# Modulated transformer block with RWKV mixing, routed experts and two attention layers

A Trainium2 kernel in Tile, and a series of changes to it. Each change is traced through the code, then its result is given.

The kernel runs three sections over 256 tokens of width 1024: a gMLP and RWKV mixing section, a routed MoE over 32 experts, and two attention layers, each followed by a feed-forward part. PE forms the products in PSUM, many of them as three matmuls over high and low halves of the operands, and ACT and DVE evacuate them; POOL takes part of the combining in SBUF. Weights are staged by DMA through `staging`, which rotates the list `rings` and takes a tile from the pool that stood first. A generator chain, `mods`, computes the modulation columns `modc` in small steps that `fill` and `need` place between other work. Slots per tag and the tracked reads and writes of each tile order the engines.

## The inputs

The reference program's inputs, by name, type and shape:

~~~text
x: float32 [1, 256, 1024]
c: float32 [1, 1024]
ada_w: float32 [1, 1024, 6144]
ada_b: float32 [1, 6144]
norm1_g: float32 [1, 1024]
w_in: float32 [1, 1024, 2720]
gmlp_ln_w: float32 [1, 512]
gmlp_ln_b: float32 [1, 512]
gmlp_ws: float32 [1, 8, 128, 128]
gmlp_bs: float32 [1, 8, 128]
rwkv_mu: float32 [1, 1696]
rwkv_w0: float32 [1, 512]
rwkv_w2: float32 [1, 32, 512]
rwkv_a0: float32 [1, 512]
rwkv_a2: float32 [1, 32, 512]
rwkv_g2: float32 [1, 96, 512]
rwkv_k_k: float32 [1, 512]
rwkv_k_a: float32 [1, 512]
rwkv_r_k: float32 [1, 8, 64]
rwkv_gn_w: float32 [1, 512]
rwkv_gn_b: float32 [1, 512]
w_out: float32 [1, 1024, 1024]
norm2_g: float32 [1, 1024]
router_group_w: float32 [1, 1024, 4]
router_group_b: float32 [1, 4]
router_expert_w: float32 [1, 1024, 32]
router_expert_b: float32 [1, 32]
moe_w_gate: float32 [1, 32, 1024, 512]
moe_w_up: float32 [1, 32, 1024, 512]
moe_w_down: float32 [1, 32, 512, 1024]
final_norm_g: float32 [1024]
c_2: float32 [1, 1024]
w_mod_2: float32 [2, 1024, 6144]
b_mod_2: float32 [2, 6144]
g_mix_pre_2: float32 [2, 1024]
g_mix_post_2: float32 [2, 1024]
w_qkv_2: float32 [2, 1024, 3072]
w_o_2: float32 [2, 1024, 1024]
w_fg_2: float32 [1, 1024, 16]
b_fg_2: float32 [1, 16]
g_ffn_pre_2: float32 [2, 1024]
g_ffn_post_2: float32 [2, 1024]
w_ffn_gate_2: float32 [2, 1024, 2816]
w_ffn_up_2: float32 [2, 1024, 2816]
w_conv_2: float32 [2, 3, 2816]
b_conv_2: float32 [2, 2816]
w_ffn_down_2: float32 [2, 2816, 1024]
~~~

## The kernel

This version passes the check below. Parts that the changes do not touch are left out, as marked.

~~~python
import math
from contextlib import ExitStack
from functools import partial
from itertools import chain
import concourse.bass as bass
import concourse.tile as tile
from concourse import mybir
F32 = mybir.dt.float32
F32R = mybir.dt.float32r
BF16 = mybir.dt.bfloat16
I32 = mybir.dt.int32
AF = mybir.ActivationFunctionType
OP = mybir.AluOpType
PSUM = bass.MemoryType.PSUM
AX = mybir.AxisListType
D = 1024
S = 256
KT = 8
HD = 64
EPS = 1e-6
BIG = 6
FILL_A = (1, 1, 1, 6, 5)
FILL = (((0, 2, 2, 1, 2, 2, 2, 1), 6, (1, 1, 1, 0) * 4 + (1, 1, 0, 0, 0, 0), 0),
        ((0,) * 8, 6, (0,) * 22, 0))
def bcast_rows(ap, n=128):
    return bass.AP(tensor=ap.tensor, offset=ap.offset, ap=[[0, n]] + [list(x) for x in ap.ap])
def block(ctx, tc, A, out, dbg=None):
    nc = tc.nc
    PE, ACT, DVE, POOL, SP = nc.tensor, nc.scalar, nc.vector, nc.gpsimd, nc.sync
    const = ctx.enter_context(tc.tile_pool(name="const", bufs=1))
    ring = ctx.enter_context(tc.tile_pool(name="ring", bufs=6))
    rings = [ring]
    bigp = ctx.enter_context(tc.tile_pool(name="big", bufs=BIG))
    def big8(name, shape, dt=F32):
        return bigp.tile(shape, dt, name=name, tag="w")
    split = []
    psum = ctx.enter_context(tc.tile_pool(name="psum", bufs=4, space=PSUM))
    def dump(name, ap):
        if dbg is not None:
            dbg(nc, name, ap)
    def pmm():
        return psum.tile([128, 512], F32, tag="mm", name="pmm")
    def pacc():
        return psum.tile([128, 512], F32, tag="acc", name="pacc")
    jp = const.tile([128, 128], F32, name="jp")
    POOL.iota(jp, pattern=[[1, 128]], base=0, channel_multiplier=-1, allow_small_or_imprecise_dtypes=True)
    ident = const.tile([128, 128], F32, name="ident")
    DVE.tensor_scalar(ident, jp, 0.0, None, op0=OP.is_equal)
    ge = const.tile([128, 128], F32, name="ge")
    DVE.tensor_scalar(ge, jp, 0.0, None, op0=OP.is_ge)
    gt = const.tile([128, 128], F32, name="gt")
    DVE.tensor_scalar(gt, jp, 0.0, None, op0=OP.is_gt)
    sel = const.tile([128, 1], F32, name="sel")
# ... lines 54 to 56 left out
    R = {}
    rows = [const.tile([128, 128], F32, name=f"rows{i}") for i in range(2)]
# ... lines 59 to 61 left out
    def add_rows(key, src, q=ACT, t=1):
        n, w = src.shape
        r = nrow[t]
        R[key] = (t, r)
        nrow[t] += n
        q.dma_start(out=rows[t][r:r + n, 0:w], in_=src)
# ... lines 68 to 71 left out
    x_sb = const.tile([128, 2, D], F32, name="x_sb")
    for i in range(2):
        SP.dma_start(out=x_sb[:, i, :], in_=A["x"][0, 128 * i:128 * i + 128, :])
    brow = const.tile([128, 256], F32, name="brow")
# ... lines 76 to 92 left out
    colt = [const.tile([128, 128], F32, name=f"cols{i}") for i in range(2)]
    def turn_rows(t):
        p = pmm()
        PE.transpose(p[:, 0:128], rows[t], ident)
        DVE.tensor_copy(colt[t], p[:, 0:128])
    turn_rows(0)
    turn_rows(1)
    bcol = const.tile([128, 2, 128], F32, name="bcol")
# ... lines 101 to 103 left out
    DVE.tensor_copy(bcol, pb[:, 0:256].rearrange("p (a r) -> p a r", a=2))
    def colr(key, n, o=0):
        t, r = R[key]
        return colt[t][:, r + o:r + o + n]
    def col(key, i):
        return colr(key, 1, i)
    cst = const.tile([128, 2, KT, 32], F32, name="cst")
    DVE.tensor_copy(cst[:, 0], colr("c", 8)[:, :, None].to_broadcast([128, KT, 32]))
    csil = const.tile([128, 8], F32, name="csil")
    ACT.activation(csil, colr("c2", 8), AF.Silu)
    DVE.tensor_copy(cst[:, 1], csil[:, :, None].to_broadcast([128, KT, 32]))
    rw = const.tile([128, KT, 36], F32, name="rw")
    ACT.dma_start(out=rw[:, :, 0:4], in_=A["router_group_w"][0].rearrange("(k p) c -> p k c", p=128))
    ACT.dma_start(out=rw[:, :, 4:36], in_=A["router_expert_w"][0].rearrange("(k p) c -> p k c", p=128))
    rb = const.tile([128, 36], F32, name="rb")
    ACT.dma_start(out=rb[:, 0:4], in_=bcast_rows(A["router_group_b"][0]))
    ACT.dma_start(out=rb[:, 4:36], in_=bcast_rows(A["router_expert_b"][0]))
    io8 = const.tile([128, 8], F32, name="io8")
    POOL.iota(io8, pattern=[[1, 8]], base=0, channel_multiplier=0, allow_small_or_imprecise_dtypes=True)
    slot = const.tile([128, 64], F32, name="slot")
    POOL.iota(slot, pattern=[[1, 64]], base=-1000, channel_multiplier=0, allow_small_or_imprecise_dtypes=True)
    ones = const.tile([128, 128], F32, name="ones")
    POOL.memset(ones, 1.0)
    def staging(shape, name):
        rings.append(rings.pop(0))
        return rings[-1].tile(shape, F32, name=name, tag="w")
    def load_cols(w, c0, n):
        t = staging([128, 8, 256], "wcols")
        SP.dma_start(out=t[:, :, 0:n], in_=w.rearrange("(k p) c -> p k c", p=128)[:, :, c0:c0 + n])
        return t
    def load_rows(w, r0, n=2):
        t = staging([128, 2, 1024], "wrows")
        SP.dma_start(out=t[:, 0:n, :], in_=w[r0:r0 + 128 * n, :].rearrange("(k p) c -> p k c", p=128))
        return t
    def split_w(src):
        sh = list(src.shape)
        n = sh[1] * sh[2]
        hi, lo = (split[-1].tile([128, 1024], F32R, name="w" + t, tag=t)[:, 0:n].rearrange("p (a b) -> p a b", a=sh[1])
                  for t in ("hi", "lo"))
        ACT.activation(hi, src, AF.Copy)
        DVE.tensor_tensor(lo, src, hi.bitcast(F32), op=OP.subtract)
        return hi, lo
    gmp = ctx.enter_context(tc.tile_pool(name="gm", bufs=1))
    modc = const.tile([128, 18, 8], F32, name="modc")
    done = set()
    gv = [pmm]
    def modulation(w, which, m, r0):
        gm = gmp.tile([128, 4, 256], F32, name="gm")
        for q in range(4):
            wt = load_cols(w, 1024 * m + 256 * q, 256)
            pg = gv[-1]()
            for kt in range(KT):
                j = kt % 4
                PE.matmul(pg[32 * j:32 * j + 32, 0:256], cst[:, which, kt, :], wt[:, kt, :],
                          start=kt < 4, stop=kt >= 4)
            ACT.activation(gm[:, q, :], pg[:, 0:256], AF.Copy)
            if q < 3:
                yield
        p = gv[-1]()
        for q in range(4):
            for a in range(2):
                PE.matmul(p[:, 2 * q + a:2 * q + a + 1], gm[:, q, 128 * a:128 * a + 128], sel,
                          start=True, stop=True)
        j = (r0 // 4) + m
        DVE.tensor_tensor(modc[:, j, :].rearrange("p (q a) -> p q a", a=2), p[:, 0:8].rearrange("p (q a) -> p q a", a=2),
                          bcol[:, :, 4 * j:4 * j + 4].rearrange("p a q -> p q a"), op=OP.add)
        done.add(j)
        yield
    mods = chain(*([modulation(A["ada_w"][0], 0, m, 0) for m in (1, 0, 2, 4, 3, 5)]
                   + [modulation(A["w_mod_2"][ly], 1, m, 24 + 24 * ly) for ly in range(2) for m in (1, 0, 2, 4, 3, 5)]))
    def fill(n):
        for _ in range(n):
            next(mods, None)
    def need(*js):
        while not done.issuperset(js):
            next(mods)
    nrm = ctx.enter_context(tc.tile_pool(name="nrm", bufs=2))
    def rsqrt(v, name="rsq"):
        n = v.shape[1]
        sh = [v.shape[0], n]
        yt = nrm.tile([128, n], F32, name=name + "y", tag=f"rsy{n}")
        it = nrm.tile([128, n], I32, name=name + "i", tag=f"rsi{n}")
        ht = nrm.tile([128, n], F32, name=name + "h", tag=f"rsh{n}")
        tt = nrm.tile([128, n], F32, name=name + "t", tag=f"rst{n}")
        y, ii, h, t = (a[0:sh[0], :] for a in (yt, it, ht, tt))
        DVE.tensor_scalar(ii, v.bitcast(I32), 1, None, op0=OP.logical_shift_right)
        DVE.tensor_scalar(h, v, -0.5, None, op0=OP.mult)
        DVE.tensor_scalar(y.bitcast(I32), ii, -1.0, float(0x5F3759DF), op0=OP.mult, op1=OP.add)
        for _ in range(3):
            if n <= 2:
                for j in range(n):
                    c = slice(j, j + 1)
                    DVE.scalar_tensor_tensor(t[:, c], y[:, c], h[:, c], y[:, c], op0=OP.mult, op1=OP.mult)
                for j in range(n):
                    c = slice(j, j + 1)
                    DVE.scalar_tensor_tensor(y[:, c], t[:, c], 1.5, y[:, c], op0=OP.add, op1=OP.mult)
            else:
                DVE.tensor_tensor(t, y, y, op=OP.mult)
                DVE.tensor_tensor(t, t, h, op=OP.mult)
                DVE.scalar_tensor_tensor(y, t, 1.5, y, op0=OP.add, op1=OP.mult)
        return y
    LNEXP = "natural_log_exp_and_others"
    epsc = const.tile([128, 1], F32, name="epsc")
    POOL.memset(epsc, EPS)
    def act_set(name):
        tc.keep_in_program_order(ACT.preload_act_table_set(name))
    def square_sum(src, ss):
        j = nrm.tile([128, D], BF16, name="sqj", bufs=1)[:, 0:src.shape[1]]
        ACT.activation(j, src, AF.Square, accum_out=ss)
    def rstd(ss):
        h, y, t, r = (nrm.tile([128, 1], F32, name="rs" + n, bufs=4) for n in "hytr")
        DVE.tensor_scalar(h, ss, -0.5 / D, -0.5 * EPS, op0=OP.mult, op1=OP.add)
        ACT.activation(y, ss, AF.Ln, scale=1.0 / D, bias=epsc)
        ACT.activation(y, y, AF.Exp, scale=-0.5)
        DVE.scalar_tensor_tensor(t, y, h, y, op0=OP.mult, op1=OP.mult)
        DVE.scalar_tensor_tensor(r, t, 1.5, y, op0=OP.add, op1=OP.mult)
        return r
    def rstd_x():
        r = []
        for i in range(2):
            ss = nrm.tile([128, 1], F32, name="ssx", bufs=4)
            square_sum(x_sb[:, i, :], ss)
            r.append(rstd(ss))
        return r
    def norm_T(G, SH, hi, lo):
        dg = []
        for r in rstd_x():
            d = nrm.tile([128, 128], F32, name="dg")
            DVE.tensor_scalar(d, ident, r, None, op0=OP.mult)
            dg.append(d)
        for kt in range(KT):
            p = pmm()
            for i in range(2):
                PE.matmul(p[:, 128 * i:128 * i + 128], x_sb[:, i, 128 * kt:128 * kt + 128], dg[i], start=i == 0,
                          stop=i == 1, skip_group_check=True)
            ACT.activation(hi[:, kt, :], p[:, 0:256], AF.Identity, scale=G[:, kt:kt + 1], bias=SH[:, kt:kt + 1])
            f = nrm.tile([128, S], F32, name="hf")
            if kt % 2:
                ACT.activation(f, p[:, 0:256], AF.Identity, scale=G[:, kt:kt + 1], bias=SH[:, kt:kt + 1])
                POOL.tensor_tensor(lo[:, kt, :], f, hi[:, kt, :].bitcast(F32), op=OP.subtract)
            else:
                DVE.tensor_scalar(f, p[:, 0:256], G[:, kt:kt + 1], SH[:, kt:kt + 1], op0=OP.mult, op1=OP.add)
                DVE.tensor_tensor(lo[:, kt, :], f, hi[:, kt, :].bitcast(F32), op=OP.subtract)
    def mm3(p, a, b, first, last):
        PE.matmul(p, a[0], b[0], start=first, stop=False, skip_group_check=True)
        PE.matmul(p, a[0], b[1], start=False, stop=False, skip_group_check=True)
        PE.matmul(p, a[1], b[0], start=False, stop=last, skip_group_check=True)
    def bcast_cols(dst, c):
        for n in range(2):
            p = pmm()
            for a in range(4):
                PE.matmul(p[:, 128 * a:128 * a + 128], c[:, 4 * n + a:4 * n + a + 1].to_broadcast([128, 128]), ident,
                          start=a == 0, stop=a == 3, skip_group_check=True)
            ACT.activation(dst[:, 512 * n:512 * n + 512], p, AF.Copy)
    with ExitStack() as c1:
        pool = c1.enter_context(tc.tile_pool(name="blk1", bufs=1))
        split.append(c1.enter_context(tc.tile_pool(name="split1", bufs=2)))
        act_set(LNEXP)
        need(1)
        G1 = const.tile([128, 8], F32, name="G1")
# ... lines 264 to 271 left out
        def qf(name):
            return pool.tile([128, 1032], F32, name=name, tag="q", bufs=10)
        def qt(name):
            return qf(name)[:, 0:1024].rearrange("p (a b) -> p a b", a=4)
# ... lines 276 to 278 left out
        omu = pool.tile([128, 14], F32, name="omu")
        DVE.tensor_scalar(omu, colr("mu", 14), -1.0, 1.0, op0=OP.mult, op1=OP.add)
        oka = pool.tile([128, 4], F32, name="oka")
        DVE.tensor_scalar(oka, colr("k_a", 4), -1.0, 1.0, op0=OP.mult, op1=OP.add)
        tI = pool.tile([128, 128], I32, name="tI")
        sI = pool.tile([128, 128], I32, name="sI")
        POOL.iota(tI, pattern=[[0, 128]], base=0, channel_multiplier=1)
        POOL.iota(sI, pattern=[[1, 128]], base=0, channel_multiplier=0)
        off = pool.tile([128, 6, 128], F32, name="off")
        offT = pool.tile([128, 128], F32, name="offT")
        mq = pool.tile([128, 128], F32, name="mq")
# ... lines 290 to 299 left out
        mK = pool.tile([128, 2, 128], F32, name="mK")
        DVE.tensor_copy(mK[:, 0, :], gt)
        DVE.tensor_copy(mK[:, 1, :], ge)
        EH = math.exp(-0.5)
        cmx = pool.tile([128, 129], F32, name="cmx")
# ... lines 305 to 307 left out
        hsel = pool.tile([128, 4, 8], F32, name="hsel")
        DVE.memset(hsel, 0.0)
        bones = pool.tile([128, 128], F32, name="bones")
# ... lines 311 to 315 left out
        hselT = pool.tile([8, 4, 128], F32, name="hselT")
# ... lines 317 to 321 left out
        w2a = pool.tile([128, 512], F32, name="w2a", tag="tmp2", bufs=3)[0:33]
        ACT.dma_start(out=w2a[0:32, :], in_=A["rwkv_w2"][0])
        ACT.dma_start(out=w2a[32:33, :], in_=A["rwkv_w0"])
        a2t = pool.tile([128, 512], F32, name="a2t", tag="tmp2", bufs=3)[0:64]
        ACT.dma_start(out=a2t[32:64, :], in_=A["rwkv_a2"][0])
        g2t = pool.tile([128, 512], F32, name="g2t", tag="tmp2", bufs=3)[0:96]
        ACT.dma_start(out=g2t, in_=A["rwkv_g2"][0])
        def proj_T(c0, n, ms, sink):
            wt = load_cols(w_in, c0, n)
            b = 0
            for w in ms:
                hi, lo = split_w(wt[:, :, b:b + w])
                b += w
                p = pmm()
                for kt in range(KT):
                    mm3(p[0:w, 0:S], (hi[:, kt, :], lo[:, kt, :]), (hh[:, kt, :], hl[:, kt, :]),
                        kt == 0, kt == KT - 1)
                sink(p)
        def mix(dst, p, w, mi):
            ACT.activation(dst, p[0:w, 0:S], AF.Copy, scale=omu[0:w, mi:mi + 1])
            DVE.scalar_tensor_tensor(dst[:, 1:S], p[0:w, 0:S - 1], colr("mu", 1, mi)[0:w], dst[:, 1:S],
                                     op0=OP.mult, op1=OP.add)
        zl = pool.tile([64, S], F32, name="zl")
        zg = pool.tile([96, S], F32, name="zg")
        lor = [(zl, 64, 12), (zg, 96, 13)]
        proj_T(2560, 160, [64, 96], lambda p: mix(lor[0][0], p, *lor.pop(0)[1:]))
        twx = pool.tile([33, S], F32, name="twx")
# ... lines 349 to 376 left out
        lsc = pool.tile([128, 4], F32, name="lsc")
# ... lines 378 to 380 left out
        def three(dst, c0, mi):
            n = [0]
            def sink(p):
                mix(dst[:, n[0], :], p, 128, mi + n[0])
                n[0] += 1
            for c in range(2):
                proj_T(c0 + 256 * c, 256, [128, 128], sink)
        three(kT, 1536, 4)
        rn = pmm()
        for q in range(4):
            sq = pool.tile([128, S], F32, name="sq", tag="tmp1", bufs=3)
# ... lines 392 to 395 left out
        rv = pool.tile([128, 16], F32, name="rv")
# ... lines 397 to 401 left out
        rnT = pool.tile([8, S], F32, name="rnT")
        DVE.tensor_copy(rnT, p[0:8, 0:S])
        AR = b8("AR").rearrange("p (q c x) t -> p q c x t", q=4, c=2)
        Bt, Kt, km = qt("Bt"), qt("Kt"), qt("km")
        b8h = lambda n: b8(n).rearrange("p (h c) t -> p h (c t)", h=8)
        BP, KP = b8h("BP"), b8h("KP")
# ... lines 408 to 411 left out
        for q in range(4):
            p = pmm()
            PE.matmul(p[:, 0:S], hselT[:, q, :], rnT, start=True, stop=True)
            kk = pool.tile([128, S], F32, name="kk", tag="tmp1", bufs=3)
# ... lines 416 to 441 left out
        bsr = pool.tile([8, 128], F32, name="bsr")
# ... lines 443 to 469 left out
        for i in range(2):
            bst = pool.tile([128, 6], F32, name="bst", bufs=2)
            bag = pool.tile([128, 2], F32, name="bag", bufs=2)
            DVE.bn_stats(bst, vg[:, i, :])
            DVE.bn_aggr(bag, bst)
            lv = pool.tile([128, 1], F32, name="lv", bufs=2)
# ... lines 476 to 488 left out
        V = tok(qt("V"), 2)
# ... lines 490 to 494 left out
        BK = tok(qt("BK"), 2)
# ... lines 496 to 500 left out
        NT, RB, XT = b8("NT"), b8("RB"), b8("XT")
        pm = [pacc(), pacc()]
        py = [pacc(), pacc()]
        two = lambda m: m[:, None, :].to_broadcast([128, 2, 128])
        for q in range(4):
            fill(FILL_A[0])
            for e in range(2):
                h = 2 * q + e
# ... lines 509 to 518 left out
        for q in range(4):
            fill(FILL_A[1])
            for e in range(2):
                h = 2 * q + e
# ... lines 523 to 527 left out
                ma = pool.tile([128, 2, 2, 128], F32, name="ma", tag="tmp2", bufs=3)
                DVE.tensor_tensor(ma, p.rearrange("p (c x t) -> p c x t", c=2, x=2),
                                  mK[:, None, :, :].to_broadcast([128, 2, 2, 128]), op=OP.mult)
                for c in range(2):
                    o = slice(64 * h, 64 * h + 64)
                    PE.matmul(pm[c][:, o], ma[:, c, 0, :], V[:, c, o], start=h == 0, stop=h == 7, skip_group_check=True)
                    PE.matmul(py[c][:, o], ma[:, c, 1, :], V[:, c, o], start=h == 0, stop=h == 7, skip_group_check=True)
        rh, yb = tok(qt("rh"), 2), tok(qt("yb"), 2)
        for c in range(2):
            ACT.activation(rh[:, c, :], pm[c], AF.Copy)
            ACT.activation(yb[:, c, :], py[c], AF.Copy)
        gv.append(pacc)
        Y, W = b8("Y"), b8("W")
        G4 = [slice(4 * g, 4 * g + 4) for g in range(4)]
        v4 = lambda a: a.rearrange("p (c t) -> p c t", t=128)
        bc = lambda m: m[:, None, :].to_broadcast([128, 4, 128])
        def products(g, lhsT, rhs):
            p = pmm()
            for sl in range(4):
                PE.matmul(p[:, 128 * sl:128 * sl + 128], lhsT[:, 4 * g + sl, :],
                          rhs if len(rhs.shape) == 2 else rhs[:, 4 * g + sl, :], start=sl == 0, stop=sl == 3,
                          skip_group_check=True)
            return v4(p)
        def turned(g, src):
            p = pmm()
            for sl in range(4):
                PE.transpose(p[:, 128 * sl:128 * sl + 128], src[:, 4 * g + sl, :], ident)
            return v4(p)
        for g in range(4):
            ACT.activation(Y[:, G4[g]], turned(g, XT), AF.Copy)
        for l in range(1, 6):
            fill(FILL_A[2])
            for g in range(4):
                DVE.tensor_tensor(W[:, G4[g]], products(g, NT, Y), bc(off[:, l, :]), op=OP.mult)
# ... lines 562 to 576 left out
            DVE.tensor_copy(XT[0:64, 8 * g:8 * g + 8, 64:128], v3(p[0:64]))
        yh = b8r("yh")
        yl = b8r("yl")
        op = []
        w_out = []
        def project_out(kt):
            p = pmm()
            for i in range(2):
                src = ug if kt < 4 else yb
                PE.transpose(p[:, 128 * i:128 * i + 128], src[:, i, 128 * (kt % 4):128 * (kt % 4) + 128], ident)
            if kt < 4:
                ACT.activation(yh[:, kt, :], p[:, 0:S], AF.Copy)
                DVE.tensor_tensor(yl[:, kt, :], p[:, 0:S], yh[:, kt, :].bitcast(F32), op=OP.subtract)
            else:
                q = kt - 4
                yf = pool.tile([128, S], F32, name="yf", tag="tmp1", bufs=3)
                DVE.scalar_tensor_tensor(yf, p[:, 0:S], col("gn_w", q), gT[:, q, :], op0=OP.mult, op1=OP.mult)
                DVE.tensor_tensor(yf, yf, Xg[:, q, :], op=OP.add)
                ACT.activation(yh[:, kt, :], yf, AF.Copy)
                DVE.tensor_tensor(yl[:, kt, :], yf, yh[:, kt, :].bitcast(F32), op=OP.subtract)
            if kt % 2 == 0:
                w_out.append(load_rows(A["w_out"][0], 128 * kt))
            hi, lo = split_w(w_out[-1][:, kt % 2:kt % 2 + 1, :])
            for i in range(2):
                ts = slice(128 * i, 128 * i + 128)
                for n in range(2):
                    ns = slice(512 * n, 512 * n + 512)
                    mm3(op[i][n], (yh[:, kt, ts], yl[:, kt, ts]), (hi[:, 0, ns], lo[:, 0, ns]), kt == 0, kt == 7)
        U = tok(qt("U"), 2)
        st = pool.tile([128, 8, 64], F32, name="st")
        POOL.memset(st, 0.0)
        ysq2 = tok(qt("ysq"), 16)
        for c in range(2):
# ... lines 610 to 616 left out
            for h in range(8):
                o = slice(64 * h, 64 * h + 64)
                PE.matmul(p[:, o], XT[:, 8 * c + h, :], rh[:, c, o], start=h == 0, stop=h == 7, skip_group_check=True)
            ACT.activation(U[:, c, :], p, AF.Copy)
            if c == 0:
                p = pmm()
                for q in range(4):
                    for e in range(2):
                        o = slice(128 * q + 64 * e, 128 * q + 64 * e + 64)
                        r = p[E2[e], 64 * q:64 * q + 64]
                        PE.matmul(r, BK[:, 1, o], V[:, 0, o], start=q == 0, stop=False, skip_group_check=True)
                        PE.matmul(r, BK[:, 0, o], U[:, 0, o], start=False, stop=True, skip_group_check=True)
                for e in range(2):
                    DVE.tensor_tensor(st[E2[e], e::2, :], v3(p[E2[e], 0:256]),
                                      lsc[E2[e], :, None].to_broadcast([64, 4, 64]), op=OP.mult)
            p = pmm()
            for h in range(8):
                o = slice(64 * h, 64 * h + 64)
                PE.matmul(p[:, o], RB[:, 8 * c + h, :], U[:, c, o], start=h == 0, stop=c == 0 and h == 7, skip_group_check=True)
            if c:
                for h in range(8):
                    PE.matmul(p[:, 64 * h:64 * h + 64], AR[:, h // 2, 1, 1, :], st[:, h, :], start=False, stop=h == 7,
                              skip_group_check=True)
            DVE.tensor_tensor(yb[:, c, :], p, yb[:, c, :], op=OP.add)
        for i in range(2):
            y3 = yb[:, i, :].rearrange("p (h v) -> p h v", v=64)
            s1 = pool.tile([128, 8], F32, name="s1", bufs=2)
# ... lines 644 to 648 left out
            s2 = pool.tile([128, 8], F32, name="s2", bufs=2)
            DVE.tensor_reduce(s2, ysq, axis=AX.X, op=OP.add)
            DVE.tensor_scalar(s2, s2, 1.0 / 64, 64e-5, op0=OP.mult, op1=OP.add)
            ry = rsqrt(s2, "gn")
            DVE.tensor_tensor(y3, y3, ry[:, :, None].to_broadcast([128, 8, 64]), op=OP.mult)
        dump("yb", yb)
        fill(FILL_A[3])
        gv.pop()
        op += [[pacc() for _ in range(2)] for _ in range(2)]
        for kt in range(4):
            project_out(kt)
        fill(FILL_A[4])
        need(2)
        ga = tok(qt("ga"), 2)
        bcast_cols(ga.rearrange("p a b -> p (a b)"), modc[:, 2, :])
        need(4)
        need(3)
        for kt in range(4, KT):
            project_out(kt)
        for i in range(2):
            for n in range(2):
# ... lines 670 to 673 left out
    with ExitStack() as c2:
        pool = c2.enter_context(tc.tile_pool(name="blk2", bufs=1))
        G2 = pool.tile([128, 8], F32, name="G2")
        DVE.scalar_tensor_tensor(G2, modc[:, 4, :], 1.0, colr("n2g", 8), op0=OP.add, op1=OP.mult)
        big = lambda n: pool.tile([128, D], F32, name=n, tag="big", bufs=2)
        S2 = modc[:, 3, :]
# ... lines 680 to 685 left out
        xT = pool.tile([128, KT, S], F32, name="xT", tag="xg", bufs=2)
# ... lines 687 to 699 left out
        r = rstd_x()
        need(5)
        ga2 = big("ga2")
        bcast_cols(ga2, modc[:, 5, :])
        need(6, 7)
        L = pool.tile([128, 2, 36], F32, name="L")
        for i in range(2):
            DVE.scalar_tensor_tensor(L[:, i, :], pl[:, 64 * i:64 * i + 36], r[i], rb, op0=OP.mult, op1=OP.add)
        t8 = lambda n, k=8: pool.tile([128, 2, k], F32, name="r_" + n)
        bb = lambda a, k: a.to_broadcast([128, 2, k])
        def first_max(v, k, n):
            m = t8(n + "m", 1)
            DVE.tensor_reduce(m, v, axis=AX.X, op=OP.max)
            c = t8(n + "c", k)
            DVE.tensor_tensor(c, v, bb(m, k), op=OP.is_equal)
            DVE.scalar_tensor_tensor(c, c, -64.0, io8[:, None, 0:k].to_broadcast([128, 2, k]), op0=OP.mult, op1=OP.add)
            f = t8(n + "f", 1)
            DVE.tensor_reduce(f, c, axis=AX.X, op=OP.min)
            o = t8(n + "o", k)
            DVE.tensor_tensor(o, c, bb(f, k), op=OP.is_equal)
            return m, o
# ... lines 721 to 727 left out
        pr = pool.tile([128, 2, 8, 4], F32, name="pr")
# ... lines 729 to 749 left out
        M = pool.tile([128, 2, 32], F32, name="M")
        Wt = pool.tile([128, 2, 32], F32, name="Wt")
# ... lines 752 to 757 left out
        PE.matmul(p[:, 0:32], gt, M[:, 0, :], start=True, stop=True, skip_group_check=True)
        PE.matmul(p[:, 32:64], ones, M[:, 0, :], start=False, stop=False, skip_group_check=True)
        PE.matmul(p[:, 32:64], gt, M[:, 1, :], start=False, stop=True, skip_group_check=True)
        pc = pmm()
        PE.matmul(pc[:, 0:32], ones, M[:, 0, :], start=True, stop=False)
        PE.matmul(pc[:, 0:32], ones, M[:, 1, :], start=False, stop=True)
        most = pool.tile([128, 1], F32, name="most")
        DVE.tensor_reduce(most, pc[:, 0:32], axis=AX.X, op=OP.max)
        mosti = pool.tile([128, 1], I32, name="mosti")
        DVE.tensor_copy(mosti, most)
        pos = pool.tile([128, 2, 32], F32, name="pos")
# ... lines 769 to 771 left out
        xh = pool.tile([128, 2, D], F32R, name="xh")
        xl = pool.tile([128, 2, D], F32R, name="xl")
        for i in range(2):
            ACT.activation(xh[:, i, :], x_sb[:, i, :], AF.Copy, scale=r[i])
            xf = pool.tile([128, D], F32, name="xf", tag=("oh", "ol")[i])
            ACT.activation(xf, x_sb[:, i, :], AF.Copy, scale=r[i])
            POOL.tensor_tensor(xl[:, i, :], xf, xh[:, i, :].bitcast(F32), op=OP.subtract)
        wg, wu, wd = A["moe_w_gate"][0], A["moe_w_up"][0], A["moe_w_down"][0]
        rings[:] = [bigp] * BIG + [ring] * 6
        later = iter([f for q2 in range(16) for f in
                      [partial(load_cols, w[2 * q2 + a], 256 * n, 256) for w in (wg, wu) for n in range(2) for a in range(2)]
                      + [partial(load_rows, wd[2 * q2 + a], 256 * f2) for f2 in range(2) for a in range(2)]])
        ahead = [next(later)() for _ in range(6 + BIG)]
        def staged_moe():
            t = next(later, None)
            if t:
                ahead.append(t())
            return ahead.pop(0)
        def crowded():
            tmp = lambda n, shape, tag, b, dt=F32: pool.tile(shape, dt, name=n, tag=tag, bufs=b)
# ... lines 792 to 800 left out
            with tc.If(n_most > 64):
                with tc.tile_pool(name="over", bufs=1) as op_, tc.For_i(0, 32) as e:
                    pe_ = op_.tile([128, 2, 1], F32, name="pe_")
                    we_ = op_.tile([128, 2, 1], F32, name="we_")
# ... lines 805 to 818 left out
                    wo = op_.tile([128, 2, 1], F32, name="wo")
                    for b in range(2):
                        bs = slice(128 * b, 128 * b + 128)
                        p = pmm()
                        for i in range(2):
# ... lines 824 to 857 left out
        for quad in range(8):
            D4 = pool.tile([128, 2, 4, 64], F32R, name="D4", bufs=2)
# ... lines 860 to 862 left out
            xg = pool.tile([128, KT, 256], F32, name="xg", bufs=2)
# ... lines 864 to 875 left out
            for pr_ in range(2):
# ... lines 877 to 882 left out
                DT = pool.tile([128, S], F32R, name="DT", bufs=2)
# ... lines 884 to 887 left out
                wsl = pool.tile([128, 1], F32, name="wsl", bufs=2)
# ... lines 889 to 891 left out
                for w in (wg, wu):
                    p = pmm()
                    for n in range(2):
                        wt = [staged_moe() for e in es]
                        for kt in range(KT):
                            for a in range(2):
                                PE.matmul(p[64 * a:64 * a + 64, 256 * n:256 * n + 256], xg[:, kt, lc(es[a])], wt[a][:, kt, :],
                                          start=n == 0 and kt == 0, stop=kt == KT - 1, skip_group_check=True)
                    pgu.append(p)
                ac = pool.tile([128, 512], F32, name="ac", bufs=2)
                ACT.activation(ac, pgu[0], AF.Silu)
# ... lines 903 to 908 left out
                hT = pool.tile([128, 4, 128], F32, name="hT", bufs=2)
# ... lines 910 to 920 left out
                oh = pool.tile([128, D], F32R, name="oh", bufs=1)
                ol = pool.tile([128, D], F32R, name="ol", bufs=1)
                for n in range(2):
                    ns = slice(512 * n, 512 * n + 512)
                    yf = pool.tile([128, 512], F32, name="yg", bufs=2)
                    DVE.scalar_tensor_tensor(yf, pd[n], wsl, ga2[:, ns], op0=OP.mult, op1=OP.mult)
# ... lines 927 to 929 left out
                for n in range(2):
                    ns = slice(512 * n, 512 * n + 512)
                    for i in range(2):
                        PE.matmul(yp[i][n], DT[:, 128 * i:128 * i + 128], oh[:, ns], start=first, stop=False,
                                  skip_group_check=True)
                        PE.matmul(yp[i][n], DT[:, 128 * i:128 * i + 128], ol[:, ns], start=False, stop=last,
                                  skip_group_check=True)
            if quad == 1:
                crowded()
        for i in range(2):
            for n in range(2):
                ns = slice(512 * n, 512 * n + 512)
                DVE.tensor_tensor(x_sb[:, i, ns], yp[i][n], x_sb[:, i, ns], op=OP.add)
        rings[:] = [ring]
        fnb = big("fnb")
        bcast_cols(fnb, colr("fng", 8))
        dump("x2", x_sb)
        r = rstd_x()
# ... lines 948 to 950 left out
    with ExitStack() as c3:
        pool = c3.enter_context(tc.tile_pool(name="blk3", bufs=1))
        split.append(c3.enter_context(tc.tile_pool(name="split3", bufs=4)))
        lt = pool.tile([128, 128], F32, name="lt")
        DVE.tensor_scalar(lt, jp, 0.0, None, op0=OP.is_lt)
        cmask = pool.tile([128, 384], F32, name="cmask")
# ... lines 957 to 959 left out
        kz = [pool.tile([128, 2, S], F32, name=f"kz{i}") for i in range(2)]
        for t in kz:
            POOL.memset(t, 0.0)
        E2 = [slice(0, 64), slice(64, 128)]
        diag = lambda a: a.rearrange("p (b t) -> p b t", b=3)[:, 0:3:2, :]
        gt2 = gt[:, None, :].to_broadcast([128, 2, 128])
        def act_stationary(rows_of, lh, acc):
            for k2 in range(4):
                wt = rows_of(k2)
                for a in range(2):
                    kt = 2 * k2 + a
                    hi, lo = split_w(wt[:, a:a + 1, :])
                    for i in range(2):
                        ts = slice(128 * i, 128 * i + 128)
                        for n in range(2):
                            ns = slice(512 * n, 512 * n + 512)
                            mm3(acc[i][n], (lh[0][:, kt, ts], lh[1][:, kt, ts]), (hi[:, 0, ns], lo[:, 0, ns]),
                                kt == 0, kt == 7)
        def post(acc, gb):
            t = big8("pt", [128, 2, D])
            for i in range(2):
                s2 = nrm.tile([128, 2], F32, name="ss2", bufs=4)
                for n in range(2):
                    ns = slice(512 * n, 512 * n + 512)
                    square_sum(acc[i][n], s2[:, n:n + 1])
                    DVE.tensor_tensor(t[:, i, ns], acc[i][n], gb[:, ns], op=OP.mult)
                ss = nrm.tile([128, 1], F32, name="ssx", bufs=4)
                DVE.tensor_tensor(ss, s2[:, 0:1], s2[:, 1:2], op=OP.add)
                DVE.scalar_tensor_tensor(x_sb[:, i, :], t[:, i, :], rstd(ss), x_sb[:, i, :], op0=OP.mult, op1=OP.add)
        for ly in range(2):
            md = lambda m: modc[:, 6 + 6 * ly + m, :]
            wq = A["w_qkv_2"][ly]
            need(6 + 6 * ly, 7 + 6 * ly)
            crow = pool.tile([128, 128], F32, name="crow", bufs=2)
            DVE.memset(crow, 0.0)
            ACT.dma_start(out=crow[0:66, :], in_=A["w_conv_2"][ly].rearrange("k (n p) -> (k n) p", p=128))
            ACT.dma_start(out=crow[66:88, :], in_=A["b_conv_2"][ly].rearrange("(n p) -> n p", p=128))
            cc = pool.tile([128, 128], F32, name="cc", bufs=2)
# ... lines 998 to 1000 left out
            gc = pool.tile([128, 4, 8], F32, name="gc", bufs=2)
            DVE.scalar_tensor_tensor(gc[:, 0, :], md(1), 1.0, colr("mpre", 8, 8 * ly), op0=OP.add, op1=OP.mult)
            gb = [pool.tile([128, D], F32, name=f"gb{i}", bufs=1) for i in range(2)]
# ... lines 1004 to 1012 left out
            if ly == 1:
                wf = pool.tile([128, KT, 16], F32, name="wf")
                ACT.dma_start(out=wf, in_=A["w_fg_2"][0].rearrange("(k p) c -> p k c", p=128))
                wfh = pool.tile([128, KT, 16], F32R, name="wfh")
                wfl = pool.tile([128, KT, 16], F32R, name="wfl")
# ... lines 1018 to 1022 left out
                lf = pool.tile([16, S], F32, name="lf")
                la = pool.tile([16, S], F32, name="la")
# ... lines 1025 to 1030 left out
                lft = pool.tile([128, 2, 16], F32, name="lft")
# ... lines 1032 to 1035 left out
                cum = pool.tile([128, 2, 16], F32, name="cum")
# ... lines 1037 to 1041 left out
                ncT = pool.tile([128, S], F32, name="ncT")
# ... lines 1043 to 1049 left out
            wide = lambda n, b: pool.tile([128, 384], F32, name=n, bufs=b)
            staged = {}
            def project(pq):
                if pq % 2 == 0:
                    staged["q"] = load_cols(wq, 128 * pq, 256)
                    staged["k"] = load_cols(wq, 1024 + 128 * pq, 256)
                o = slice(128 * (pq % 2), 128 * (pq % 2) + 128)
                mv = pool.tile([128, S], F32, name="mv", bufs=2)
                for n in "qk":
                    hi, lo = split_w(staged[n][:, :, o])
                    p = pmm()
                    for kt in range(KT):
                        mm3(p[:, 0:S], (hi[:, kt, :], lo[:, kt, :]), (hh[:, kt, :], hl[:, kt, :]), kt == 0, kt == KT - 1)
                    if (n == "q") == (ly == 0):
                        ACT.activation(mv, p[:, 0:S], AF.Copy, scale=HD ** -0.5)
                    else:
                        for e in range(2):
                            ACT.activation(kz[pq % 2][E2[e], e, :], p[E2[e], 0:S], AF.Copy)
                return kz[pq % 2], mv
            def stick_scores(pq, z1, mv):
                pz = [pacc(), pacc()]
                for e in range(2):
# ... lines 1072 to 1084 left out
            def stick_weights(lb, lm):
                at = [wide("at", 2) for _ in range(2)]
                for e in range(2):
                    pa = pacc()
                    PE.matmul(pa[:, 0:384], lt, lm[e], start=True, stop=False, skip_group_check=True)
                    PE.matmul(pa[:, 128:256], ones, lm[e][:, 256:384], start=False, stop=True, skip_group_check=True)
                    DVE.tensor_tensor(lb[e], pa[:, 0:384], lb[e], op=OP.add)
                    ACT.activation(at[e], lb[e], AF.Exp)
                    DVE.tensor_tensor(diag(at[e]), diag(at[e]), gt2, op=OP.mult)
                return at
            T2 = [slice(0, 128), slice(128, 384)]
            cm2 = [cmask[:, 256:384], cmask[:, 128:384]]
            def forget_scores(pq, z1, mv):
                pz = [pacc(), pacc()]
                for e in range(2):
                    PE.matmul(pz[e][:, 0:128], z1[:, e, 0:128], mv[:, 0:128], start=True, stop=False, skip_group_check=True)
                    PE.matmul(pz[e][:, 128:384], z1[:, e, 128:256], mv, start=False, stop=False, skip_group_check=True)
                    sl = ident[:, 2 * pq + e:2 * pq + e + 1].to_broadcast([128, 128])
                    PE.matmul(pz[e][:, 0:128], sl, ncT[:, 0:128], start=False, stop=True, skip_group_check=True)
                    PE.matmul(pz[e][:, 128:384], sl, ncT, start=False, stop=True, skip_group_check=True)
                lg, pp = ([wide(n, 4) for _ in range(2)] for n in ("lb", "lm"))
                for e in range(2):
                    h = 2 * pq + e
                    nm = pool.tile([128, 2], F32, name="nm", bufs=4)
                    sm = pool.tile([128, 2], F32, name="sm", bufs=4)
# ... lines 1110 to 1119 left out
            def forget_weights(pp):
                at = [wide("at", 2) for _ in range(2)]
                for e in range(2):
                    pa = pacc()
                    for b in range(3):
                        PE.transpose(pa[:, 128 * b:128 * b + 128], pp[e][:, 128 * b:128 * b + 128], ident)
                    ACT.activation(at[e], pa[:, 0:384], AF.Copy)
                return at
            scores, weights = ((stick_scores, stick_weights), (forget_scores, forget_weights))[ly]
            sc = scores(0, *project(0))
            nxt = project(1)
            for pq in range(8):
                cur = sc
                if pq < 7:
                    sc = scores(pq + 1, *nxt)
                at = weights(*cur)
                if pq < 6:
                    nxt = project(pq + 2)
                po = pmm()
                for e in range(2):
                    hs = slice(64 * (2 * pq + e), 64 * (2 * pq + e) + 64)
                    PE.matmul(po[E2[e], 0:256], vs[:, 0, hs], at[e][:, 0:256], start=True, stop=False, skip_group_check=True)
                    PE.matmul(po[E2[e], 128:256], vs[:, 1, hs], at[e][:, 256:384], start=False, stop=True,
                              skip_group_check=True)
                ACT.activation(oh[:, pq, :], po[:, 0:S], AF.Copy)
                DVE.tensor_tensor(ol[:, pq, :], po[:, 0:S], oh[:, pq, :].bitcast(F32), op=OP.subtract)
                fill(FILL[ly][0][pq])
            need(8 + 6 * ly)
            DVE.tensor_tensor(gc[:, 2, :], md(2), colr("mpost", 8, 8 * ly), op=OP.mult)
            bcast_cols(gb[0], gc[:, 2, :])
            acc = [[pacc() for _ in range(2)] for _ in range(2)]
            act_stationary(lambda k: load_rows(A["w_o_2"][ly], 256 * k), (oh, ol), acc)
            fill(FILL[ly][1])
            post(acc, gb[0])
            dump(f"xa{ly}", x_sb)
            hh, hl = hT2("hh"), hT2("hl")
            need(10 + 6 * ly, 9 + 6 * ly)
            DVE.scalar_tensor_tensor(gc[:, 1, :], md(4), 1.0, colr("fpre", 8, 8 * ly), op0=OP.add, op1=OP.mult)
            norm_T(gc[:, 1, :], md(3), hh, hl)
            need(11 + 6 * ly)
            DVE.tensor_tensor(gc[:, 3, :], md(5), colr("fpost", 8, 8 * ly), op=OP.mult)
            bcast_cols(gb[1], gc[:, 3, :])
            acc = [[pacc() for _ in range(2)] for _ in range(2)]
            late = []
            def down(f, wt, ah, al):
                hi, lo = split_w(wt)
                for i in range(2):
                    ts = slice(128 * i, 128 * i + 128)
                    for n in range(2):
                        ns = slice(512 * n, 512 * n + 512)
                        mm3(acc[i][n], (ah[:, ts], al[:, ts]), (hi[:, 0, ns], lo[:, 0, ns]), f == 0, f == 21)
            for f2 in range(11):
                wgt = load_cols(A["w_ffn_gate_2"][ly], 256 * f2, 256)
                wut = load_cols(A["w_ffn_up_2"][ly], 256 * f2, 256)
                wdt = load_rows(A["w_ffn_down_2"][ly], 256 * f2)
                for b in range(2):
                    f = 2 * f2 + b
                    o = slice(128 * b, 128 * b + 128)
                    pgu = []
                    for wt in (wgt, wut):
                        p = pmm()
                        hi, lo = split_w(wt[:, :, o])
                        for kt in range(KT):
                            mm3(p[:, 0:S], (hi[:, kt, :], lo[:, kt, :]), (hh[:, kt, :], hl[:, kt, :]), kt == 0, kt == KT - 1)
                        pgu.append(p)
                    g, u = pgu
                    cv = pool.tile([128, S], F32, name="cv", bufs=3)
# ... lines 1187 to 1193 left out
                    ah = pool.tile([128, S], F32R, name="ah", bufs=3)
                    al = pool.tile([128, S], F32R, name="al", bufs=3)
                    ACT.activation(ah, cv, AF.Copy)
                    DVE.tensor_tensor(al, cv, ah.bitcast(F32), op=OP.subtract)
                    if late:
                        down(*late.pop())
                    late.append((f, wdt[:, b:b + 1, :], ah, al))
                    fill(FILL[ly][2][f])
            down(*late.pop())
            fill(FILL[ly][3])
            post(acc, gb[1])
            dump(f"xf{ly}", x_sb)
        for i in range(2):
            SP.dma_start(out=out[0, 128 * i:128 * i + 128, :], in_=x_sb[:, i, :])
_INS = ['x', 'c', 'ada_w', 'ada_b', 'norm1_g', 'w_in', 'gmlp_ln_w', 'gmlp_ln_b', 'gmlp_ws', 'gmlp_bs', 'rwkv_mu',
# ... lines 1209 to 1213 left out
def kernel(**inputs):
# ... lines 1215 to 1217 left out
    from concourse.bass_utils import run_bass_kernel_spmd as _run
    nc = _bacc.Bacc("TRN2", target_bir_lowering=False, num_devices=1)
    arrays, aps = {}, {}
    for name in _INS:
        a = _np.ascontiguousarray(inputs[name])
        arrays[f"in_{name}_dram"] = a
        aps[name] = nc.dram_tensor(f"in_{name}_dram", a.shape, mybir.dt.from_np(a.dtype), kind="ExternalInput").ap()
    out = nc.dram_tensor("out_0_dram", (1, S, D), F32, kind="ExternalOutput").ap()
    with _tile.TileContext(nc) as tc, ExitStack() as ctx:
        block(ctx, tc, aps, out)
    r = _run(nc, [arrays], core_ids=[0])
    return r.results[0]["out_0_dram"]
~~~

## The check

Each version is built for the chip and then run in the instruction-level simulator with its race detector on. The run must end, and the outputs must be finite and agree with the reference within bounds. A version can fail by a data race (a PSUM bank conflict among them), a semaphore race, a deadlock, NaN or inf, wrong values, a read of memory that it has not written, or a refusal by the build. The simulator fills memory that was never written with NaN and refuses most reads of bytes that still belong to an earlier tile. Tile gives a tile its slot at its first write; tiles of one tag take their slots in the order in which the code first writes them, while other ready work may be reordered; a deadlock over slots is found when the kernel is built.

## Change 1, to the kernel above

~~~diff
--- before.py
+++ after.py
@@ -19,7 +19,7 @@
 HD = 64
 EPS = 1e-6
 BIG = 6
-FILL_A = (1, 1, 1, 6, 5)
+FILL_A = (1, 1, 1, 8)
 FILL = (((0, 2, 2, 1, 2, 2, 2, 1), 6, (1, 1, 1, 0) * 4 + (1, 1, 0, 0, 0, 0), 0),
         ((0,) * 8, 6, (0,) * 22, 0))
 def bcast_rows(ap, n=128):
@@ -146,12 +146,11 @@
     gmp = ctx.enter_context(tc.tile_pool(name="gm", bufs=1))
     modc = const.tile([128, 18, 8], F32, name="modc")
     done = set()
-    gv = [pmm]
     def modulation(w, which, m, r0):
         gm = gmp.tile([128, 4, 256], F32, name="gm")
         for q in range(4):
             wt = load_cols(w, 1024 * m + 256 * q, 256)
-            pg = gv[-1]()
+            pg = pmm()
             for kt in range(KT):
                 j = kt % 4
                 PE.matmul(pg[32 * j:32 * j + 32, 0:256], cst[:, which, kt, :], wt[:, kt, :],
@@ -159,7 +158,7 @@
             ACT.activation(gm[:, q, :], pg[:, 0:256], AF.Copy)
             if q < 3:
                 yield
-        p = gv[-1]()
+        p = pmm()
         for q in range(4):
             for a in range(2):
                 PE.matmul(p[:, 2 * q + a:2 * q + a + 1], gm[:, q, 128 * a:128 * a + 128], sel,
@@ -536,7 +535,6 @@
         for c in range(2):
             ACT.activation(rh[:, c, :], pm[c], AF.Copy)
             ACT.activation(yb[:, c, :], py[c], AF.Copy)
-        gv.append(pacc)
         Y, W = b8("Y"), b8("W")
         G4 = [slice(4 * g, 4 * g + 4) for g in range(4)]
         v4 = lambda a: a.rearrange("p (c t) -> p c t", t=128)
@@ -577,7 +575,7 @@
             DVE.tensor_copy(XT[0:64, 8 * g:8 * g + 8, 64:128], v3(p[0:64]))
         yh = b8r("yh")
         yl = b8r("yl")
-        op = []
+        op = [[pacc() for _ in range(2)] for _ in range(2)]
         w_out = []
         def project_out(kt):
             p = pmm()
@@ -652,17 +650,15 @@
             ry = rsqrt(s2, "gn")
             DVE.tensor_tensor(y3, y3, ry[:, :, None].to_broadcast([128, 8, 64]), op=OP.mult)
         dump("yb", yb)
-        fill(FILL_A[3])
-        gv.pop()
-        op += [[pacc() for _ in range(2)] for _ in range(2)]
         for kt in range(4):
             project_out(kt)
-        fill(FILL_A[4])
         need(2)
         ga = tok(qt("ga"), 2)
         bcast_cols(ga.rearrange("p a b -> p (a b)"), modc[:, 2, :])
         need(4)
         need(3)
+        need(5)
+        fill(FILL_A[3])
         for kt in range(4, KT):
             project_out(kt)
         for i in range(2):
~~~

The change drops `gv` so that `modulation` always draws its PSUM tiles from `pmm`, creates the `op` accumulators earlier, and gathers the two late fills into a `need(5)` and one `fill(FILL_A[3])` between the halves of `project_out`. Two things are to be checked: whether the four `mm` slots can always be freed in the order written, and whether `op` keeps its partial sums across the `modulation` steps.

`modulation` draws one `pg` per step. Eight matmuls write it, and `ACT.activation(gm[:, q, :], pg[:, 0:256], AF.Copy)` reads it before the next `pmm()`. Its last `p` is read by the `DVE.tensor_tensor` into `modc`. The tiles of `products`, `turned`, `bcast_cols` and `project_out` are each evacuated before the following `pmm()`. First writes of tag `mm` go in code order, and each slot that these tiles take is freed by a reader that needs no later `mm` tile. `gm` has one buffer, which waits only for earlier `sel` matmuls.

Each `op` tile takes its slot at its first `mm3`, in `project_out(0)`, not at `pacc()`. By then `pm` and `py` have been copied to `rh` and `yb`, so four `acc` slots come free.

A `[128, 512]` fp32 tile is one 2 KiB bank: four `mm` and four `acc` banks. The Trainium skill, "PSUM — Partial Sum Buffer", confines a first matmul's clearing to the bank it writes. The steps from `need(2)` to `fill(FILL_A[3])` write `mm` banks, so kt 4 to 7 add onto the sums of kt 0 to 3.

Verdict: it passes the check.

Result: the version passed the check.

## Change 2, on top of change 1

~~~diff
--- before.py
+++ after.py
@@ -19,7 +19,7 @@
 HD = 64
 EPS = 1e-6
 BIG = 6
-FILL_A = (1, 1, 1, 8)
+FILL_A = (1, 1, 1, 6, 5)
 FILL = (((0, 2, 2, 1, 2, 2, 2, 1), 6, (1, 1, 1, 0) * 4 + (1, 1, 0, 0, 0, 0), 0),
         ((0,) * 8, 6, (0,) * 22, 0))
 def bcast_rows(ap, n=128):
@@ -650,15 +650,15 @@
             ry = rsqrt(s2, "gn")
             DVE.tensor_tensor(y3, y3, ry[:, :, None].to_broadcast([128, 8, 64]), op=OP.mult)
         dump("yb", yb)
+        fill(FILL_A[3])
         for kt in range(4):
             project_out(kt)
+        fill(FILL_A[4])
         need(2)
         ga = tok(qt("ga"), 2)
         bcast_cols(ga.rearrange("p a b -> p (a b)"), modc[:, 2, :])
         need(4)
         need(3)
-        need(5)
-        fill(FILL_A[3])
         for kt in range(4, KT):
             project_out(kt)
         for i in range(2):
~~~

The change splits the single late fill into `fill(FILL_A[3])` before the first four `project_out` calls and `fill(FILL_A[4])` after them, and drops `need(5)` there. Two things are to be checked: whether `modc[:, 5, :]` is written before `bcast_cols(ga2, modc[:, 5, :])` reads it, and whether the `ring` and `mm` slots that `modulation` takes at the new places can all be freed.

`need(5)` still stands just before `ga2 = big("ga2")` and its `bcast_cols`. It calls `next(mods)` until `done` holds 5, and `done.add(j)` follows the `DVE.tensor_tensor` that writes `modc[:, j, :]`. A modulation is four steps, and 5 is sixth in the order (1, 0, 2, 4, 3, 5), so step 24 writes it. `need(1)` runs 4 steps, the two `q` loops and the `l` loop 4 + 4 + 5, the late fills 6 + 5: at least 28. The column is written in the first section, ahead of its reader.

`rings` is `[ring]` here, with six slots. A step stages one `wt`, read only by its own eight matmuls. At `fill(FILL_A[3])` the chunk loop's `p` tiles already have their readers into `rh`, `U`, `st` and `yb`. At `fill(FILL_A[4])` the rows loaded at kt 2 have had their last `split_w` at kt 3.

`op` holds the four `acc` slots, while `modulation` draws `pmm`. ACT empties `pg` into `gm` and DVE empties `p` into `modc` within the step, so no slot waits on later work.

Verdict: it passes the check.

Result: the version passed the check.

## Change 3, to the kernel above

~~~diff
--- before.py
+++ after.py
@@ -1136,10 +1136,11 @@
                 if pq < 6:
                     nxt = project(pq + 2)
                 po = pmm()
+                hs = [slice(64 * (2 * pq + e), 64 * (2 * pq + e) + 64) for e in range(2)]
                 for e in range(2):
-                    hs = slice(64 * (2 * pq + e), 64 * (2 * pq + e) + 64)
-                    PE.matmul(po[E2[e], 0:256], vs[:, 0, hs], at[e][:, 0:256], start=True, stop=False, skip_group_check=True)
-                    PE.matmul(po[E2[e], 128:256], vs[:, 1, hs], at[e][:, 256:384], start=False, stop=True,
+                    PE.matmul(po[E2[e], 0:256], vs[:, 0, hs[e]], at[e][:, 0:256], start=True, stop=False, skip_group_check=True)
+                for e in range(2):
+                    PE.matmul(po[E2[e], 128:256], vs[:, 1, hs[e]], at[e][:, 256:384], start=False, stop=True,
                               skip_group_check=True)
                 ACT.activation(oh[:, pq, :], po[:, 0:S], AF.Copy)
                 DVE.tensor_tensor(ol[:, pq, :], po[:, 0:S], oh[:, pq, :].bitcast(F32), op=OP.subtract)
@@ -1156,9 +1157,6 @@
             need(10 + 6 * ly, 9 + 6 * ly)
             DVE.scalar_tensor_tensor(gc[:, 1, :], md(4), 1.0, colr("fpre", 8, 8 * ly), op0=OP.add, op1=OP.mult)
             norm_T(gc[:, 1, :], md(3), hh, hl)
-            need(11 + 6 * ly)
-            DVE.tensor_tensor(gc[:, 3, :], md(5), colr("fpost", 8, 8 * ly), op=OP.mult)
-            bcast_cols(gb[1], gc[:, 3, :])
             acc = [[pacc() for _ in range(2)] for _ in range(2)]
             late = []
             def down(f, wt, ah, al):
@@ -1199,6 +1197,10 @@
                         down(*late.pop())
                     late.append((f, wdt[:, b:b + 1, :], ah, al))
                     fill(FILL[ly][2][f])
+                    if f == 12:
+                        need(11 + 6 * ly)
+                        DVE.tensor_tensor(gc[:, 3, :], md(5), colr("fpost", 8, 8 * ly), op=OP.mult)
+                        bcast_cols(gb[1], gc[:, 3, :])
             down(*late.pop())
             fill(FILL[ly][3])
             post(acc, gb[1])
~~~

The change issues both `start=True` matmuls into `po` before the two accumulating ones, and moves the computation of `gb[1]` into the `f2` loop after `f == 12`. Two things are to be checked: whether the second `start=True` leaves the written-bits of `po[E2[0]]` set, and whether `need(11 + 6 * ly)` there finds `ring` slots while `wgt`, `wut` and `wdt` await later reads.

`E2` is `[slice(0, 64), slice(64, 128)]`, so the two `start=True` matmuls write partitions 0 to 63 and 64 to 127 of the bank. The Trainium skill, "PSUM — Partial Sum Buffer", says a first matmul clears bits over the bank on the 32-partition quadrants it writes. The second therefore clears quadrants 2 and 3, and quadrants 0 and 1 keep their bits over columns 0 to 255. Both later matmuls into `po[E2[e], 128:256]` find set bits and add. The `at` tag has two slots, exactly the two tiles read here.

f = 12 is f2 = 6, b = 0. `down` for f = 11 has just run, so the earlier `wdt` is finished. `wgt`, `wut` and `wdt` hold three of `ring`'s six slots.

In layer 0, `need(10 + 6 * ly, 9 + 6 * ly)` has finished column 9, the one before 11, and the loop's fills through f = 12 give 10 steps, more than the four of column 11. In layer 1 column 15 precedes 17, so four steps or fewer remain. Each stages one tile, freed by its eight matmuls. `gv[-1]` is `pmm`, `bcast_cols` uses `pmm`, and `post(acc, gb[1])` reads afterwards.

Verdict: it passes the check.

Result: the version passed the check.

## Change 4, to the kernel above

~~~diff
--- before.py
+++ after.py
@@ -536,7 +536,6 @@
         for c in range(2):
             ACT.activation(rh[:, c, :], pm[c], AF.Copy)
             ACT.activation(yb[:, c, :], py[c], AF.Copy)
-        gv.append(pacc)
         Y, W = b8("Y"), b8("W")
         G4 = [slice(4 * g, 4 * g + 4) for g in range(4)]
         v4 = lambda a: a.rearrange("p (c t) -> p c t", t=128)
@@ -577,7 +576,7 @@
             DVE.tensor_copy(XT[0:64, 8 * g:8 * g + 8, 64:128], v3(p[0:64]))
         yh = b8r("yh")
         yl = b8r("yl")
-        op = []
+        op = [[pacc() for _ in range(2)] for _ in range(2)]
         w_out = []
         def project_out(kt):
             p = pmm()
@@ -653,8 +652,6 @@
             DVE.tensor_tensor(y3, y3, ry[:, :, None].to_broadcast([128, 8, 64]), op=OP.mult)
         dump("yb", yb)
         fill(FILL_A[3])
-        gv.pop()
-        op += [[pacc() for _ in range(2)] for _ in range(2)]
         for kt in range(4):
             project_out(kt)
         fill(FILL_A[4])
~~~

The change removes the switch of `gv` to `pacc` and back, so `modulation` stays on `pmm`, and creates the four `op` tiles before `project_out` is defined. Two things are to be checked: whether the `mm` slots suffice for `modulation` beside `products`, `turned` and the chunk loop, and whether the `acc` slots of `pm` and `py` are released before `op` is first written.

`gv` stays `[pmm]`, so each `gv[-1]()` takes an `mm` slot. `modulation` writes `pg` with eight matmuls and ACT copies it to `gm`; its final `p` goes by DVE to `modc`. The tile of `products` is read by the `DVE.tensor_tensor` into `W` or `XT`, that of `turned` by the `ACT.activation` into `Y`. In the chunk loop the `p` tiles go to `rh`, `U`, `st` and `yb`, each before the next `pmm()`. `fill(FILL_A[2])` opens an `l` pass, and `fill(FILL_A[3])` follows the chunk loop. Tag `mm` is first written in code order, and every slot that these tiles take is freed by a reader that needs no later `mm` tile.

`pm` and `py` are four tiles, all the slots of tag `acc`. Their last readers are the copies into `rh` and `yb`, which stand before `Y, W = b8("Y"), b8("W")` and depend only on earlier work.

The new `pacc()` calls take no slot. `op` gets its four at the `mm3` of kt = 0 in `project_out`, after those copies release them. Later modulation steps write `mm` banks, so `op` accumulates to kt = 7 undisturbed.

Verdict: it passes the check.

Result: the version passed the check.
